# A change to a kernel

A Trainium2 kernel in raw Bass. Each change is traced through the code before it is run; then its result is given, and at the end why.

## The inputs

From the reference program:

~~~python
D_MODEL = 1024
BATCH = 1
SEQ = 256
DEPTH = 1
HEAD_DIM = 64
GRID_W = 64
NA_HEADS = 8
NA_WIN_ROWS = 8
NA_WIN_COLS = 16
NA_QCOL_BLOCK = 16
NA_KCOL_BLOCK = NA_QCOL_BLOCK + NA_WIN_COLS
DIL_CONFIGS = ((128, 1), (512, 4), (2048, 16))
DIL_HEADS_PER_GROUP = 4
DIL_N_GROUPS = len(DIL_CONFIGS)
DIL_QBLOCK = 64
ROT_DIM = HEAD_DIM // 4
ROPE_THETA = 500000.0
NA_WIDTH = NA_HEADS * HEAD_DIM
DIL_WIDTH = DIL_N_GROUPS * DIL_HEADS_PER_GROUP * HEAD_DIM
DIL_OUT_WIDTH = DIL_HEADS_PER_GROUP * HEAD_DIM
IN_WIDTH = 3 * NA_WIDTH + 3 * DIL_WIDTH + 2 * D_MODEL
PEER_HEADS = 8
PEER_NKEYS = 128
PEER_NEXPERTS = PEER_NKEYS * PEER_NKEYS
PEER_QDIM = 256
PEER_TOPK = 16
PEER_CHUNK = 256
PLE_DIM = 256
RMS_EPS = 1e-6
CHUNK = 64
Q_BLOCK = 128
MIX_WIDTH = D_MODEL
POOL_WIDTH = MIX_WIDTH // 2
POOL_WINDOWS = (2, 4, 8, 16)
POOL_GROUPS = len(POOL_WINDOWS)
POOL_GROUP_DIM = POOL_WIDTH // POOL_GROUPS
ATTN_WIDTH = MIX_WIDTH - POOL_WIDTH
DIFF_HEAD_DIM = 64
D_FF = 2816
EPS = 1e-6
def setup_inputs(seed=0):
    out = dict(first_inputs(seed))
    for name, value in second_inputs(seed + 1).items():
        if name != "x":
            out[name + "_2"] = value
    return out
def setup_inputs(seed=0):
    import zlib
    import numpy as np
    out = dict(_drawn_inputs(seed))
    spreads = {}
    factors = {'qk_norm_na': 3.072,
     'qk_norm_dil': 3.832,
     'norm_ple': 5.058,
     'lambda_q1_2': 2.919,
     'conv_b_2': 5.147,
     'pool_scale_2': 2.752,
     'attn_norm_g_2': 3.005,
     'norm_ffn_g_2': 3.534}
    for name, (base, spread) in spreads.items():
        noise = np.random.default_rng([zlib.crc32(name.encode()), seed]).standard_normal(out[name].shape)
        drawn = base * np.exp(spread * noise) if base else spread * noise
        out[name] = jnp.asarray(drawn.astype(out[name].dtype))
    for name, factor in factors.items():
        out[name] = (out[name] * factor).astype(out[name].dtype)
    return out
~~~

## The kernel

This version passes the check below. Parts that the changes do not touch are left out, as marked.

~~~python
import itertools
import math
from contextlib import ExitStack
import numpy as np
import concourse.bass as bass
from concourse import mybir
T = 256
NEG = -1.0e30
ROT_D = 16
NE = 128
TG = 32
W = T - TG
GROUPS = 128 // TG
NRAW = 4
NSPL = 3
# ... lines 16 to 33 left out
NC0 = _at
C1 = {}
_at = 0
for _n, _w in (("mna", 64), ("cosd", 256), ("sind", 256), ("mg0", 512), ("mg1", 256), ("mg2", 256)):
    C1[_n] = (_at, _w)
    _at += _w
NC1 = _at
C2 = {}
_at = 0
for _n, _w in (("mdf", 384), ("mean", 1536)):
    C2[_n] = (_at, _w)
    _at += _w
NC2 = _at
DENSE = (("w_in", 8, 30), ("wbna", 4, 8), ("gd", 8, 8), ("wbdil", 2, 8), ("gn", 8, 8), ("wout", 8, 8), ("wq", 8, 16),
         ("wple", 2, 8), ("wpg", 8, 8), ("w_in2", 8, 16), ("wo2", 8, 8), ("wup", 8, 44), ("wdn", 22, 8))
SLOT0 = {}
_at = 0
for _n, _k, _m in DENSE:
    SLOT0[_n] = _at
    _at += _k * _m // 8
NDENSE = _at
def load_order():
    order = [("D", i) for i in range(SLOT0["wple"])]
    order += [("U", u) for u in range(NE)] + [("V", v) for v in range(NE)]
    order += [("D", i) for i in range(SLOT0["wple"], NDENSE)]
    return order
NSLOT = len(load_order())
EXPERT = SLOT0["wple"]
AFTER = EXPERT + 2 * NE
# ... lines 63 to 68 stand in the diff
        return None
    return n - NSPL - (len(BEHIND) if AFTER + 4 <= n < AFTER + 4 + NSPL else 0)
def low_on_dve(n):
    if EXPERT + LISTED <= n <= AFTER:
        return True
    if n < EXPERT:
        return n in (1, 3, 5, 7, 9, 11, SLOT0["wout"] + 1, SLOT0["wout"] + 3, SLOT0["wq"] + 1, SLOT0["wq"] + 3)
    if AFTER <= n < SLOT0["wo2"] + 2 * NE:
        return n in [SLOT0["w_in2"] + 2 * NE + i for i in (1, 2, 3, 4)]
    return n % 2 == 1 and n >= AFTER
def peer_steps():
    u = 0
    while u < ROUTED:
        if u == ROUTED - 2:
            yield "turn", 0
        yield "u", u
        u += 1
    for m in range(W // 4):
        yield "g", m
        while (u - ROUTED) * (W // 4) < (m + 1) * BESIDE:
            yield "u", u
# ... lines 90 to 100 stand in the diff
            ahead += 1
        if j == NE // 2:
            yield "late", 0
        yield "v", j
def gather_slots():
    return {j * 107 // (TG - 1): j for j in range(TG)}
def first_steps():
    yield from (("pair", 0), ("lin", 2), ("qs", 0), ("qs", 1), ("lin", 3), ("qs", 2), ("lin", 4), ("qs", 3),
                ("lin", 5), ("qs", 4), ("lin", 6), ("tot", 0), ("qs", 5), ("lin", 7), ("qs", 6), ("va", 0), ("turn", 0),
                ("qs", 7), ("va", 1), ("stat", 0), ("va", 2), ("ft", 0), ("va", 3), ("fk", 0))
    for n in range(12):
        yield "ld", n
        yield "ev", n
        if n % 2 == 0 and n < 8:
            yield "sc", n // 2
        if n % 2 == 1 and 3 <= n <= 9:
            yield "tp", (n - 3) // 2
        if n % 2 == 0 and 4 <= n <= 10:
            yield "pv", (n - 4) // 2
        if n:
            yield "dq", n - 1
        yield "sp", n
        if n % 2 == 0 and n < 8:
            yield "ex", n // 2
        if n % 2 == 1 and n <= 7:
            yield "nm", n // 2
        if n == 0:
            yield "lam", 0
    yield from (("vd", 0), ("dq", 11), ("vd", 1), ("stat", 1), ("lam", 1), ("vd", 2), ("ft", 1), ("vd", 3), ("fk", 1),
# ... lines 130 to 145 left out
    yield from ((n, kk) for n in range(2) for kk in range(21))
    yield from ((0, 21), (1, 21))
    yield from ((n, kk) for n in range(2, 8) for kk in range(22))
# ... lines 149 to 170 left out
    def up(self, name, *keys, by=1):
        self.n[name] = self.n.get(name, 0) + by
        for k in keys:
            self.value[k] = (name, self.n[name])
        return self.sem(name), by
    def at(self, *key):
        if self.dry and key not in self.value:
            return None, 0
        name, n = self.value[key]
        return self.sem(name), n
# ... lines 181 to 183 left out
    def then_inc(self, *a):
        return self
# ... lines 186 to 193 left out
    def wait_ge(self, sem, v):
        if v > 0 and self.seen.get(id(sem), 0) < v:
            self.seen[id(sem)] = v
            self.e.wait_ge(sem, v)
def build(nc, A):
# ... lines 199 to 209 left out
    with ctx:
        K = Count(lambda name: ctx.enter_context(nc.semaphore(name)))
        up, at, place = K.up, K.at, K.place
# ... lines 213 to 221 left out
        SPL = top_.take("SPL", NSPL * 2048, f32r)
# ... lines 223 to 232 left out
        RS = top_.take("RS", 256)
        ar = Arena()
        HFt = ar.take("HF", 2048)
# ... lines 236 to 241 left out
        PS = ctx.enter_context(nc.psum_tensor("PS", [128, 4096], f32))
        XT = XTt.rearrange("p (c t) -> p c t", c=8)
        HF = HFt.rearrange("p (c t) -> p c t", c=8)
# ... lines 245 to 288 left out
        hrow, grow, erow = RS[:, 0:TG], RS[:, TG:2 * TG], RS[:, 2 * TG:3 * TG].bitcast(u32)
        ar = Arena()
        GB = ar.take("GB", NE * W).rearrange("p (i t) -> p i t", t=W)
# ... lines 292 to 347 left out
        fin = ar.take("fin", 2048).rearrange("p (c t) -> p c t", c=8)
# ... lines 349 to 357 left out
        def bank(i, w=512):
            return PS[:, 512 * i:512 * i + w]
        def psum(*key):
            return bank(place.get(key, 0))
# ... lines 362 to 369 left out
        def spl(n):
# ... lines 371 to 373 left out
            at_ = (n % NSPL) * 2048
# ... lines 375 to 378 left out
        RINGS = {"lin": (0, 1), "lin1": (0, 1, 2), "scr1": (3, 4, 5), "pv": (6,), "dtr": (2, 7, 6), "dsc": (4, 5, 3),
# ... lines 380 to 383 left out
                 "rs2": (6, 4, 5, 7), "wo": (0, 1, 4, 5), "end": (6,),
# ... lines 385 to 405 left out
        def walk(cur, nch, kch, split, evac, half=False, pair=False):
            for n in range(nch):
                for _ in range(kch):
                    cur[1] += 1
                    if cur[1] % 8 == 0:
                        if not (pair and n == 1):
                            split(cur[0] + NSPL)
                        if pair and n == 0:
                            split(cur[0] + NSPL + 1)
# ... lines 415 to 419 left out
        def walk_late(cur, split, evac):
            for n in range(8):
                evac(n)
                split(cur[0] + n + NSPL)
            cur[0] += 8
            cur[1] += 64
        def walk_down(cur, split, evac, done=()):
            for b, (n, kk) in enumerate(down_blocks()):
                if b % 8 == 7:
                    if cur[0] + NSPL not in done:
                        split(cur[0] + NSPL)
# ... lines 431 to 435 left out
        def sp_program(e):
# ... lines 437 to 445 left out
            for n in range(NSLOT):
# ... lines 447 to 464 left out
                if n == SLOT0["wq"] + NSPL + NRAW:
# ... lines 466 to 468 left out
                if n == EXPERT + NE + LATE + NSPL + NRAW:
# ... lines 470 to 475 left out
            for i in range(4):
                w.wait_ge(*at("hn", 5, 2 * i + 1))
# ... lines 478 to 480 left out
        def pe_program(e):
# ... lines 482 to 554 left out
            def warm_up():
                w.wait_ge(*at("cold"))
                for _ in range(14):
                    mm(bank(7)[:, 0:256], HF[:, 0, 0:128], HF[:, 0, :])
# ... lines 559 to 572 left out
            def norm_total(j):
                w.wait_ge(*at("sqsum", j))
                w.wait_ge(*at(*(("bank7", j) if j else ("cols",))))
                mm(bank(7 if j else 5)[:, 0:256], con("o1024").to_broadcast([128, 128]), HF[:, 0, :]).then_inc(
# ... lines 577 to 618 left out
            for what, i in first_steps():
# ... lines 620 to 626 left out
                elif what == "turn":
                    ps = take("scr1", "turn")
                    w.wait_ge(*at("rstd", 0))
                    for tt in range(2):
                        t = mm(ps[:, tt:tt + 1], RS[0:1, tt * 128:tt * 128 + 128], con("one")[0:1, :])
# ... lines 632 to 654 left out
                elif what == "lam":
                    if i == 0:
                        ps = take("scr1", "lam")
                        w.wait_ge(*at("lam2"))
                        mm(ps[:, 0:2], con("one").to_broadcast([128, 128]), lm[:, 0:2]).then_inc(
# ... lines 660 to 738 left out
            for what, i in peer_steps():
# ... lines 740 to 770 left out
                elif what == "v":
                    parts_v = [slot()]
                    w.wait_ge(*at("apart", i))
                    if i == NE - 2:
# ... lines 775 to 778 left out
                    if i == NE - 1:
# ... lines 780 to 783 left out
                    for c in (0, 1, 4, 5, 7, 6, 2, 3) if i == 0 else LAST_SUMS if i == NE - 1 else range(8):
# ... lines 785 to 787 left out
                        for v, (hi, lo) in zip(vs, parts_v):
                            s = asp[v % 4]
                            mm(o[:, 0:2 * W], hi[:, c, :], s[:, 0:2 * W], v == 0, False, True)
                            t = mm(o[:, 0:W], lo[:, c, :], s[:, 0:W], False, v == NE - 1, True)
                        if i == NE - 1:
                            t.then_inc(*up("pe_expert", ("vsum", c), *[("used", cur[0]), ("used", cur[0] - 1), ("v", i)] * (c == LAST_SUMS[-1])))
                    if i < NE - 1:
# ... lines 795 to 818 left out
            for what, i in second_steps():
# ... lines 820 to 825 left out
                elif what == "rT":
                    ps = take("scr3", "rT")
                    w.wait_ge(*at("rstd", 3))
                    for tt in range(2):
                        t = mm(ps[:, tt:tt + 1], RS[0:1, tt * 128:tt * 128 + 128], con("one")[0:1, :])
# ... lines 831 to 870 left out
            for h in range(4):
                ps = take("rs2", "rs2", h)
                w.wait_ge(*at("rs2"))
                for tt in range(2):
                    t = mm(ps[:, tt * 128:tt * 128 + 128], rs2[:, 4, tt, h:h + 1].to_broadcast([128, 128]), ident)
# ... lines 876 to 906 left out
            for c in (0, 7):
                w.wait_ge(*at(*(("sq", 5, 7) if c else ("sqsum", 5))))
                for tt in range(2):
                    t = mm(bank(7)[:, tt:tt + 1], HF[:, c, tt * 128:tt * 128 + 128], con("o1024"), c == tt == 0,
                           c == 7 and tt == 1, True)
            t.then_inc(*up("pe_norm", ("sums", 5, 7)))
            ps = take("end", "end")
            w.wait_ge(*at("rsF"))
            for tt in range(2):
                t = mm(ps[:, tt * 128:tt * 128 + 128], rsF[:, 2 + tt:3 + tt].to_broadcast([128, 128]), ident)
            t.then_inc(*up("pe_scale", ("full", "end")))
            assert cur[0] == NSLOT
        def act_program(e):
            w = Once(e)
            cur = [0, 0]
            def split(n):
                if n >= NSLOT:
                    return
                w.wait_ge(*at("raw", n))
                if n in BEHIND:
                    w.wait_ge(*at("apart", CLEARED))
                elif n >= NSPL:
                    w.wait_ge(*at("used", owner(n)))
                e.activation(spl(n)[0], raw(n), ACT.Copy).then_inc(*up("act_high", ("hi", n)))
# ... lines 931 to 933 left out
            def square(j, c):
                w.wait_ge(*at("xt", j, c))
                e.activation(HF[:, c, :], XT[:, c, :], ACT.Square).then_inc(*up("act_square", ("sq", j, c)))
            def gained(j, c):
                w.wait_ge(*at("xt", j, c))
                w.wait_ge(*at("cols"))
                e.activation(HX[j][:, 0, c, :], XT[:, c, :], ACT.Copy, scale=col(GAINS[j], c)).then_inc(
                    *up("act_norm", ("xhi", j, c)))
            def std(j, *keys):
                w.wait_ge(*at("sums", j, 7))
                w.wait_ge(*at("eps"))
                e.activation(RS, bank(7 if j else 5)[:, 0:256], ACT.Sqrt, bias=SM[:, 63:64]).then_inc(
                    *up("act_norm", ("std", j), *keys))
            def normed(j, c):
                w.wait_ge(*at("hn", j, c))
                e.activation(HS[:, 0, c, :], HF[:, c, :], ACT.Copy).then_inc(*up("act_norm", ("hhi", j, c)))
            def step():
                split(cur[0] + NSPL)
                cur[0] += 1
                cur[1] += 8
            def by_token(tag, pair, dst, factor, *key):
                w.wait_ge(*at("full", tag, pair))
                w.wait_ge(*at(*key))
                for tt in range(2):
                    e.activation(dst[:, tt], psum(tag, pair, tt)[:, 0:256], ACT.Copy, scale=factor[:, tt:tt + 1]).then_inc(
                        *up("act_copy", ("ev", tag, pair, tt)))
            def qk_chunk(i, tag, n, dst, gain):
                w.wait_ge(*at("full", tag, n))
                e.activation(dst, psum(tag, n)[:, 0:256], ACT.Copy, scale=col(gain)).then_inc(*up("act_qk", ("qkraw", i)))
# ... lines 963 to 975 left out
            def turned(tag, i, chunks):
                pt = turned_of(tag, i)
                for c in range(chunks):
# ... lines 979 to 983 left out
                    e.activation(pt[:, 2 * c:2 * c + 2, :], psum(tag, i, c).rearrange("p (j t) -> p j t", j=2),
                                 ACT.Copy).then_inc(*up("act_copy", ("probT", tag, i, c), ("ev", tag, i, c),
# ... lines 986 to 994 left out
            for what, i in first_steps():
                if what == "pair":
                    step()
                    step()
                    na_chunk(0)
                    na_chunk(1)
                elif what == "lin":
                    na_chunk(i)
                    step()
# ... lines 1004 to 1007 left out
                elif what == "turn":
                    w.wait_ge(*at("full", "turn"))
                    e.activation(rT0, psum("turn")[:, 0:2], ACT.Copy).then_inc(*up("act_copy", ("ev", "turn")))
                elif what == "stat":
# ... lines 1012 to 1016 left out
                    t.then_inc(*up("act_norm", ("sd", i), *[("bank7", "dl")] * i))
                    warm(ACT.Exp, 61)
                elif what in ("va", "vd"):
                    step()
# ... lines 1021 to 1027 left out
                    qk_chunk(8 + i, "qkd", i, qkd[:, i, :], "qdil" if i < 6 else "kdil")
                elif what == "sp":
                    step()
                elif what == "ex":
                    exps("na", 2 * i, 256, 0)
                    exps("na", 2 * i + 1, 256, 0)
                    if i == 3:
                        warm(ACT.Sqrt)
                elif what == "lam" and i == 0:
                    w.wait_ge(*at("full", "lam"))
                    e.activation(lm[:, 2:4], psum("lam")[:, 0:2], ACT.Exp).then_inc(*up("act_copy", ("ev", "lam")))
                elif what == "dex":
                    exps("dl", 2 * i, 768, 8)
                    exps("dl", 2 * i + 1, 768, 8)
                    if i == 1:
                        warm(ACT.Sigmoid)
                elif what == "dtp":
                    turned("dl", i, 3)
                elif what == "bna":
                    for n in (2 * i, 2 * i + 1):
                        w.wait_ge(*at("full", "bna", n))
                        e.activation(bnaS[:, n, :], psum("bna", n)[:, 0:256], ACT.Copy).then_inc(
                            *up("act_copy", ("ev", "bna", n)))
                    step()
                elif what in ("gd", "bdl"):
                    step()
                elif what == "sg":
                    w.wait_ge(*at("ev", "gd", 4 * i + 3))
                    e.activation(gates[:, 4 * i:4 * i + 4, :], gates[:, 4 * i:4 * i + 4, :], ACT.Sigmoid).then_inc(
# ... lines 1057 to 1065 stand in the diff
                        warm(ACT.Sqrt)
            def square_x(j):
                def f(n):
                    if n == 0 and j > 1:
                        warm(ACT.Sqrt)
                    if j < 5:
                        if n == 0:
                            w.wait_ge(*at(*(("ev", "bdl", 7) if j == 1 else ("ev", "nat", 3, 1))))
                        if n < 7:
                            ps = psum("out" if j == 1 else "wo", n)[:, 0:256]
                            w.wait_ge(*at("xnew", j, n))
                            e.activation(HX[j][:, 0, n, :], ps, ACT.Copy, scale=col(GAINS[j], n)).then_inc(
                                *up("act_norm", ("xhi", j, n)))
                            e.activation(XT[:, n, :], ps, ACT.Copy).then_inc(*up("act_x", ("xt", j, n)))
                            e.activation(HF[:, n, :], ps, ACT.Square).then_inc(*up("act_square", ("sq", j, n)))
                            return
                        gained(j, n)
                    square(j, n)
                    if j == 5:
                        e.activation(fin[:, n, :], XT[:, n, :], ACT.Copy, scale=col("nfin", n)).then_inc(
                            *up("act_norm", ("fin", n)))
                return f
            run(walk(cur, 8, 8, split, square_x(1), pair=True))
            def q_first(n):
                if n == 0:
                    std(1)
                if n < 8:
                    if n == 0:
                        w.wait_ge(*at("used", SLOT0["wout"] - 1))
                    normed(1, n)
            gq = walk(cur, 16, 8, split, q_first, pair=True)
            for n in range(17):
                next(gq, None)
                if n % 4 == 0 and n:
                    for a in range(2):
                        c4 = n // 4 - 1
                        w.wait_ge(*at("full", "sc", c4, a))
                        e.activation(Ssc[:, a, 4 * c4:4 * c4 + 4, :],
                                     psum("sc", c4, a).rearrange("p (c n) -> p c n", c=4),
                                     ACT.Copy).then_inc(*up("act_copy", ("ev", "sc", c4, a)))
            beside = gather_slots()
            def gelu(i):
                ps, t = psum("u", i)[:, 0:W], 4 * gates_before(i)
                if i >= ROUTED:
                    w.wait_ge(*at("usum", i))
                if t < W:
                    e.activation(GB[:, i, t:W], ps[:, t:W],
                                 ACT.Gelu).then_inc(*up("act_gelu", ("gelu", i), *[("ev", "u", i)] * (t == 0)))
                if t:
                    e.activation(ps[:, 0:t], ps[:, 0:t], ACT.Gelu).then_inc(*up("act_gelu", ("gelu", i)))
            def weighed(m):
                w.wait_ge(*at("marks", m))
                w.wait_ge(*at("ev", "t3", 1))
                for j in range(4):
                    q = e.activation(oh[m % 2][:, 1, j, :], oh[m % 2][:, 1, j, :], ACT.Copy,
                                     scale=T3f[:, 2, 4 * m + j:4 * m + j + 1])
                q.then_inc(*up("act_weigh", ("weighed", m)))
            for what, i in peer_steps():
# ... lines 1124 to 1130 stand in the diff
                        gelu(i)
                    else:
                        if i >= ROUTED + 2:
                            w.wait_ge(*at("usum", i - 2))
# ... lines 1135 to 1140 stand in the diff
                    if i == 6:
                        w.wait_ge(*at("hn", 1, 7))
                        e.activation(copies.rearrange("p c (g t) -> p c g t", g=GROUPS),
                                     HF[:, :, W:T].unsqueeze(2).to_broadcast([128, 8, GROUPS, TG]),
                                     ACT.Copy).then_inc(*up("act_copy", ("copies",)))
                    if i in (9, 10):
                        w.wait_ge(*at("full", "xrow", i - 9))
                        e.activation(xrow[:, 512 * (i - 9):512 * (i - 9) + 512], psum("xrow", i - 9),
                                     ACT.Copy).then_inc(*up("act_copy", ("ev", "xrow", i - 9)))
                elif what == "a":
                    w.wait_ge(*at("gated4", W // 4 - 1))
                    w.wait_ge(*at("ev", "u", i))
                    if i >= 4:
                        w.wait_ge(*at("v", i - 4))
                    e.activation(asp[i % 4][:, 0:W], GB[:, i, :], ACT.Copy).then_inc(*up("act_part", ("ahi", i)))
                elif what == "v":
                    if i == 0:
                        gelu(NE - 1)
                    if i < NE - 2:
                        split(cur[0] + NSPL)
                    cur[0] += 1
                    if i - 1 in beside:
                        j = beside[i - 1]
                        w.wait_ge(*at("dot", j))
                        e.activation(hrow[:, j:j + 1], hrow[:, j:j + 1], ACT.Gelu).then_inc(*up("act_row", ("hgelu", j)))
                        w.wait_ge(*at("hgelu", j))
                        e.activation(hrow[:, j:j + 1], hrow[:, j:j + 1], ACT.Copy,
                                     scale=grow[:, j:j + 1]).then_inc(*up("act_row", ("hrow", j)))
                    if i == NE - 8:
                        warm(ACT.Sqrt)
                    if i == NE - 16:
# ... lines 1172 to 1174 left out
                elif what == "g":
# ... lines 1176 to 1179 left out
                    e.activation(GB[:, n:NE, 4 * i:4 * i + 4],
                                 psum("g", i).rearrange("p (t i) -> p i t", t=4)[:, n:NE, :],
                                 ACT.Copy).then_inc(*up("act_gates", ("stored", i)))
# ... lines 1183 to 1186 left out
            w.wait_ge(*at("used", EXPERT + NE - 1))
# ... lines 1188 to 1216 left out
            def raw2(n):
                w.wait_ge(*at("full", "qk2", n))
                e.activation(qk2[:, n, :], psum("qk2", n)[:, 0:256], ACT.Copy).then_inc(*up("act_copy", ("raw2", n)))
            def by_token2(pair):
                by_token("nat", pair, (v2 if pair < 2 else pN)[:, :, (pair % 2) * 256:(pair % 2) * 256 + 256], rT, "ev", "rT")
            def mean(g):
                w.wait_ge(*at("full", "mean", g))
                e.activation(dT[:, g, :], psum("mean", g)[:, 0:256], ACT.Copy).then_inc(*up("act_copy", ("ev", "mean", g)))
            def pool_high(g):
                w.wait_ge(*at("full", "pl", g))
                e.activation(mixT[:, 0, g, :], psum("pl", g)[:, 0:256], ACT.Copy, scale=col("psc", g)).then_inc(
                    *up("act_high", ("plhi", g)))
            def head_high(h):
                w.wait_ge(*at("headed", h))
                e.activation(mixT[:, 0, 4 + h, :], psum("rs2", h)[:, 0:256], ACT.Copy).then_inc(*up("act_high", ("mixhi", h)))
            segs = ((0, 128), (128, 384))
            for what, i in second_steps():
                if what == "pair":
# ... lines 1235 to 1237 left out
                    step()
                    step()
                    warm(ACT.Exp, 61)
                elif what == "lin":
                    step()
                    raw2(i)
                elif what == "rT":
                    w.wait_ge(*at("full", "rT"))
                    e.activation(rT, psum("rT")[:, 0:2], ACT.Copy).then_inc(*up("act_copy", ("ev", "rT")))
# ... lines 1247 to 1258 left out
                elif what == "dt":
# ... lines 1260 to 1262 left out
                    e.activation(sb3[i % 2], psum("dt", i)[:, 0:384], ACT.Copy).then_inc(*up("act_copy", ("ev", "dt", i)))
                elif what == "nat" and i < 7:
                    step()
                    if i % 2:
                        by_token2(i // 2)
                elif what == "pv":
                    w.wait_ge(*at("full", "dp", i))
                    e.activation(osb[:, i, :], psum("dp", i)[:, 0:256], ACT.Copy).then_inc(*up("act_copy", ("osb", i)))
# ... lines 1271 to 1274 left out
                elif what == "heads":
                    w.wait_ge(*at("rs2a"))
                    w.wait_ge(*at("eps"))
                    e.activation(rs2[:, 3], rs2[:, 2], ACT.Sqrt, bias=SM[:, 63:64]).then_inc(*up("act_norm", ("rs2b",)))
# ... lines 1279 to 1281 left out
            step()
# ... lines 1283 to 1289 left out
            def up_evac(n):
# ... lines 1291 to 1296 left out
                if f >= 3:
                    w.wait_ge(*at("act", f - 3))
                for j in range(2):
                    c = f + 22 * j
                    t = e.activation(uv[:, j, :], pv[:, j, :], ACT.Identity, scale=col("cw2", c), bias=col("cb", c))
                t.then_inc(*up("act_conv", ("conv0", f)))
                if f < 21:
                    step()
                else:
                    split(DOWN + 4)
                w.wait_ge(*at("conv", f, 0))
                e.activation(uv[:, 0, :], uv[:, 0, :], ACT.Silu).then_inc(*up("act_conv", ("silu", f)))
                if 1 <= f < 9:
                    normed(4, f - 1)
            def act_high(f):
                w.wait_ge(*at("gated", f))
                e.activation(actT[:, 0, f, :], ub[f % 3][:, 0:256], ACT.Copy).then_inc(*up("act_conv", ("acthi", f)))
            step()
            step()
            std(4, ("bank7", 5))
            for f in range(22):
                if f < 21:
                    step()
                else:
                    split(DOWN + 3)
                if f:
                    act_high(f - 1)
                up_evac(2 * f + 1)
            act_high(21)
# ... lines 1326 to 1331 stand in the diff
            def split(n):
                if n < NSLOT and low_on_dve(n):
                    hi, lo = spl(n)
                    w.wait_ge(*at("hi", n))
                    e.tensor_tensor(lo, raw(n), hi.bitcast(f32), ALU.subtract).then_inc(*up("dve_low", ("lo", n)))
            def low_of(hi, lo, x, *keys):
                return e.tensor_tensor(lo, x, hi.bitcast(f32), ALU.subtract).then_inc(*up("dve_part", *keys))
            def parts(hi, lo, x, *keys):
                e.tensor_copy(hi, x).then_inc(*up("dve_part", ("phi", *keys[0])))
                w.wait_ge(*at("phi", *keys[0]))
                return low_of(hi, lo, x, *keys)
            def rstd(j):
                w.wait_ge(*at("std", j))
                e.reciprocal(RS, RS).then_inc(*up("dve_norm", ("rstd", j)))
                w.wait_ge(*at("rstd", j))
            def normed(j, c):
                e.scalar_tensor_tensor(HF[:, c, :], XT[:, c, :], col(GAINS[j], c), RS, ALU.mult,
                                       ALU.mult).then_inc(*up("dve_norm", ("hn", j, c)))
            def low(j, c):
                w.wait_ge(*at("hhi", j, c))
                e.tensor_tensor(HS[:, 1, c, :], HF[:, c, :], HS[:, 0, c, :].bitcast(f32),
                                ALU.subtract).then_inc(*up("dve_norm", ("hlo", j, c)))
            def gained(j, c):
                w.wait_ge(*at("xhi", j, c))
                w.wait_ge(*at("cols"))
                e.scalar_tensor_tensor(HX[j][:, 1, c, :], XT[:, c, :], col(GAINS[j], c), HX[j][:, 0, c, :].bitcast(f32),
                                       ALU.mult, ALU.subtract).then_inc(*up("dve_norm", ("xlo", j, c)))
            def sum_up(j, c):
                last = 7 if j < 5 else 6
                acc = bank(7 if j else 5)[:, 256:512]
                w.wait_ge(*at("sq", j, c))
                if c == 0:
                    if j:
                        w.wait_ge(*at("bank7", j))
                    e.tensor_copy(acc, HF[:, 0, :]).then_inc(*up("dve_norm", ("acc", j, 0)))
                else:
                    w.wait_ge(*at("acc", j, c - 1))
                    e.tensor_tensor(acc if c < last else HF[:, 0, :], acc, HF[:, c, :], ALU.add).then_inc(
                        *up("dve_norm", ("acc", j, c) if c < last else ("sqsum", j)))
            def scaled(tag, n, dst, j):
                w.wait_ge(*at("full", tag, n))
                w.wait_ge(*at("rstd", j))
                e.tensor_tensor(dst, psum(tag, n)[:, 0:256], RS, ALU.mult).then_inc(
# ... lines 1375 to 1377 left out
            e.memset(HF[:, 0, :], 1.0).then_inc(*up("dve_set", ("cold",)))
# ... lines 1379 to 1383 left out
            def step():
                split(cur[0] + NSPL)
                cur[0] += 1
                cur[1] += 8
# ... lines 1388 to 1412 left out
            for what, i in first_steps():
                if what == "pair":
                    step()
                    step()
                elif what in ("lin", "va", "vd", "sp"):
                    step()
                    if what == "lin" and i < 6:
                        c = 2 * i - 3
                        e.tensor_tensor(HF[:, c, :], XT[:, c, :], XT[:, c, :], ALU.mult).then_inc(
# ... lines 1422 to 1511 left out
                elif what == "bna":
                    step()
                elif what == "gd":
                    w.wait_ge(*at("full", "gd", i))
                    e.tensor_tensor(gates[:, i, :], psum("gd", i)[:, 0:256], RS, ALU.mult).then_inc(
                        *up("dve_merge", ("ev", "gd", i)))
                    step()
                elif what == "bdl":
# ... lines 1520 to 1524 left out
                    step()
                elif what == "gn":
                    ps = psum("gn", i)[:, 0:256]
                    w.wait_ge(*at("full", "gn", i))
                    e.tensor_tensor(ps, ps, RS, ALU.mult).then_inc(*up("dve_merge", ("gnraw", i)))
                    if i:
                        merged_low(i - 1)
                    step()
# ... lines 1533 to 1594 left out
            def look_up(a):
                for b in range(2):
                    ab = abf[:, b, a].unsqueeze(3).to_broadcast([128, 8, 16, 16])
                    io = con("iota")[:, 0:16].unsqueeze(1).unsqueeze(1).to_broadcast([128, 8, 16, 16])
# ... lines 1599 to 1603 left out
                for b in range(2):
                    iv = ixf[:, a].rearrange("p (h b) n -> p h b n", b=2)[:, :, b, :]
                    w.wait_ge(*at("eq", a, b))
                    e.tensor_tensor(eqs[b], eqs[b], iv.unsqueeze(2).to_broadcast([128, 8, 16, 16]),
# ... lines 1608 to 1614 left out
            def route():
# ... lines 1616 to 1622 left out
                for a in range(2):
# ... lines 1624 to 1626 left out
                    e.tensor_tensor(cv, tv[:, :, 0, 0:4].unsqueeze(3).to_broadcast([128, 8, 4, 16]),
                                    tv[:, :, 1, :].unsqueeze(2).to_broadcast([128, 8, 4, 16]),
                                    ALU.add).then_inc(*up("dve_pick", ("cand0", a)))
                    cv = cand[:, a, :, 64:112].rearrange("p h (i j) -> p h i j", i=12)
                    e.tensor_tensor(cv, tv[:, :, 0, 4:16].unsqueeze(3).to_broadcast([128, 8, 12, 4]),
                                    tv[:, :, 1, 0:4].unsqueeze(2).to_broadcast([128, 8, 12, 4]),
# ... lines 1633 to 1641 left out
                for a in range(2):
                    e.tensor_tensor(g_[:, a], scv[:, a], scv[:, a, :, 0:1].to_broadcast([128, 8, 16]),
# ... lines 1644 to 1672 left out
                for a in range(2):
                    e.tensor_tensor(g_[:, a], g_[:, a], ssum[:, 1, a].unsqueeze(2).to_broadcast([128, 8, 16]),
                                    ALU.mult).then_inc(*up("dve_pick", ("selected",)))
            def marks(m):
                if m >= 2:
                    w.wait_ge(*at("full", "g", m - 2))
                e.tensor_tensor(oh[m % 2], con("iota").unsqueeze(1).unsqueeze(1).to_broadcast([128, 2, 4, 128]),
                                T3f[:, 0:2, 4 * m:4 * m + 4].unsqueeze(3).to_broadcast([128, 2, 4, 128]),
# ... lines 1681 to 1727 left out
                    yield
                    w.wait_ge(*at("kq3", k))
                    e.scalar_tensor_tensor(dst, kq, -p2, dst, ALU.mult, ALU.add).then_inc(*up("dve_angle", ("kq4", k)))
                    yield
                    w.wait_ge(*at("kq4", k))
                    e.scalar_tensor_tensor(dst, kq, -p3, dst, ALU.mult, ALU.add).then_inc(*up("dve_angle", ("kq5", k)))
                    yield
                    w.wait_ge(*at("kq5", k))
                    if quarter:
                        e.tensor_scalar(dst, dst, math.pi / 2, None, ALU.add).then_inc(*up("dve_angle", ("kq6", k)))
                        yield
                        w.wait_ge(*at("kq6", k))
                    e.tensor_scalar(dst, dst, pi_, -pi_, ALU.min, ALU.max).then_inc(*up("dve_angle", ("angle", k)))
                    yield
            routing, turning, beside = route(), angles(), gather_slots()
            for _ in range(4):
                next(routing)
            for what, i in peer_steps():
                if what == "turn":
                    run(routing)
                    for a in range(2):
                        w.wait_ge(*at("full", "t3", a))
                        e.tensor_copy(T3f[:, :, a * 128:a * 128 + 128],
                                      psum("t3", a)[:, 0:384].rearrange("p (b t) -> p b t", b=3)).then_inc(
                            *up("dve_turn", ("ev", "t3", a)))
                    w.wait_ge(*at("ev", "t3", 1))
                    w.wait_ge(*at("full", "xrow", 1))
                    marks(0)
                    w.wait_ge(*at("selected"))
# ... lines 1757 to 1763 stand in the diff
                    if i >= ROUTED:
                        ps = psum("u", i)[:, 0:W]
                        w.wait_ge(*at("ulow", i))
                        e.tensor_tensor(ps, ps, ulow[i % 2], ALU.add).then_inc(*up("dve_sum", ("usum", i)))
# ... lines 1768 to 1773 stand in the diff
                    if i < NE - 2:
                        split(cur[0] + NSPL)
                    cur[0] += 1
                    if i in beside:
                        j = beside[i]
                        w.wait_ge(*at("urow", j))
                        w.wait_ge(*at("ev", "xrow", 1))
                        u_ = urow[j % 2]
                        e.scalar_tensor_tensor(u_, u_, 1.0, xrow, ALU.mult, ALU.mult,
                                               accum_out=hrow[:, j:j + 1]).then_inc(*up("dve_row", ("dot", j)))
                    if i - 2 in beside:
                        j = beside[i - 2]
                        w.wait_ge(*at("vrow", j))
                        w.wait_ge(*at("hrow", j))
                        if j == 0:
                            t = e.tensor_scalar(yrow, vrow[0], hrow[:, 0:1], None, ALU.mult)
                        else:
                            w.wait_ge(*at("yrow", j - 1))
                            t = e.scalar_tensor_tensor(yrow, vrow[j % 2], hrow[:, j:j + 1], yrow, ALU.mult, ALU.add)
                        t.then_inc(*up("dve_row", ("yrow", j)))
                    if i >= NE // 2:
                        next(turning, None)
                elif what == "g":
                    if i < W // 4 - 2:
                        marks(i + 2)
                    if i:
                        gated(i - 1)
                elif what == "a":
                    w.wait_ge(*at("ahi", i))
# ... lines 1803 to 1824 left out
            def pg_add(n):
                if n < 8:
                    w.wait_ge(*at("full", "pg", n))
                    e.tensor_tensor(pg[:, n, :], psum("pg", n)[:, 0:256], RS, ALU.mult).then_inc(
# ... lines 1829 to 1843 left out
            walk_late(cur, lambda n: split(n) if n < SLOT0["w_in2"] + 2 * NE + 2 else None, pg_add)
# ... lines 1845 to 1848 left out
            split(SLOT0["w_in2"] + 2 * NE + 2)
            segs = ((0, 128), (128, 384))
            for what, i in second_steps():
                if what == "pair":
                    rstd(3)
                    step()
                    rp = bank(7)[:, 256:512]
                    e.tensor_copy(rp, RS).then_inc(*up("dve_rotate", ("rstd_bank",)))
# ... lines 1857 to 1861 left out
                    step()
                elif what in ("lin", "nat"):
                    step()
# ... lines 1865 to 1938 left out
            for f in range(22):
                uv = ub[f % 3].rearrange("p (j t) -> p j t", j=2)
                pv = psum("up", f).rearrange("p (j t) -> p j t", j=2)
                if f == 0:
                    split(cur[0] + NSPL)
                    split(cur[0] + NSPL + 1)
                    rstd(4)
                if 2 * f < PLAIN:
                    w.wait_ge(*at("full", "up", f))
                    e.tensor_tensor(pv, pv, RS.unsqueeze(1).to_broadcast([128, 2, 256]),
                                    ALU.mult).then_inc(*up("dve_conv", ("scaled", f)))
                for _ in range(2):
                    if f < 21:
                        split(cur[0] + 2 + NSPL)
                    cur[0] += 1
                    cur[1] += 8
                if f == 21:
                    split(DOWN + 3)
                if f:
                    act_low(f - 1)
                w.wait_ge(*at("conv0", f))
                for j in range(2):
                    c = f + 22 * j
                    e.scalar_tensor_tensor(uv[:, j, 1:256], pv[:, j, 0:255], col("cw1", c), uv[:, j, 1:256], ALU.mult,
                                           ALU.add).then_inc(*up("dve_conv", ("conv1", f, j)))
                    w.wait_ge(*at("conv1", f, j))
                    e.scalar_tensor_tensor(uv[:, j, 2:256], pv[:, j, 0:254], col("cw0", c), uv[:, j, 2:256], ALU.mult,
                                           ALU.add).then_inc(*up("dve_conv", ("conv", f, j), *[("ev", "up", f)] * j))
                w.wait_ge(*at("silu", f))
                w.wait_ge(*at("conv", f, 1))
                e.tensor_tensor(uv[:, 0, :], uv[:, 0, :], uv[:, 1, :], ALU.mult).then_inc(*up("dve_conv", ("gated", f)))
            act_low(21)
# ... lines 1971 to 1977 stand in the diff
                                psum("end")[:, 0:256].unsqueeze(1).to_broadcast([128, 2, 256]), ALU.mult).then_inc(
                    *up("dve_norm", ("hn", 5, c + 1)))
        def pool_program(e):
            w = Once(e)
            cur = [0, 0]
            def split(n):
                if n < NSLOT and not low_on_dve(n):
                    hi, lo = spl(n)
                    w.wait_ge(*at("hi", n))
                    e.tensor_tensor(lo, raw(n), hi.bitcast(f32), ALU.subtract).then_inc(*up("pool_low", ("lo", n)))
            for n in range(NSPL):
                split(n)
            def biased(h):
                w.wait_ge(*at("c1"))
                w.wait_ge(*at("nab", h // 4))
                b = bias[:, 384 * h:384 * h + 384].rearrange("p (r c) -> p r c", r=6)
                e.tensor_tensor(b, b, c1v["mna"].unsqueeze(1).to_broadcast([128, 6, 64]), ALU.add).then_inc(
                    *up("pool_bias", ("biased", h)))
            for what, i in first_steps():
                if what in ("pair", "lin", "va", "sp", "vd", "bna", "gd", "bdl", "gn"):
                    for _ in range(2 if what == "pair" else 1):
                        split(cur[0] + NSPL)
                        cur[0] += 1
                        cur[1] += 8
                    if what == "lin" and i >= 4:
                        biased(i - 4)
                    elif what == "va":
                        biased(4 + i)
            run(walk(cur, 8, 8, split, nothing, pair=True))
# ... lines 2007 to 2013 left out
                    w.wait_ge(*at("yrow", j - 2))
                e.indirect_dma_start(vrow[j % 2], None, A["ev"].rearrange("a b c -> (a b) c"), rows_).then_inc(
                    *up(f"vrow{j % 2}", ("vrow", j), by=16))
            for what, i in peer_steps():
                if what in "uv":
                    split(cur[0] + NSPL)
                    cur[0] += 1
                if (what, i) == ("u", ROUTED + 12):
                    w.wait_ge(*at("erow"))
                    gather(0)
                if (what, i) == ("v", 0):
                    w.wait_ge(*at("used", EXPERT + NE - 1))
                    for j in range(1, TG):
                        gather(j)
            run(walk(cur, 8, 2, split, nothing))
            run(walk(cur, 8, 8, split, nothing, pair=True))
            run(walk(cur, 16, 8, split, nothing, pair=True))
            run(walk(cur, 8, 8, split, nothing, pair=True))
            def up_normed(n):
                f = n // 2
                if f < 8:
                    w.wait_ge(*at("rstd", 4))
                    e.tensor_tensor(HF[:, f, :], XT[:, f, :], RS, ALU.mult).then_inc(*up("pool_norm", ("xr", f)))
                    w.wait_ge(*at("xr", f))
                    e.tensor_scalar(HF[:, f, :], HF[:, f, :], col(GAINS[4], f), None, ALU.mult).then_inc(
                        *up("pool_norm", ("hn", 4, f)))
                if 2 <= f < 10:
                    w.wait_ge(*at("hhi", 4, f - 2))
                    e.tensor_tensor(HS[:, 1, f - 2, :], HF[:, f - 2, :], HS[:, 0, f - 2, :].bitcast(f32),
# ... lines 2043 to 2048 stand in the diff
        top_keys = len(K.value)
        block = ctx.enter_context(nc.Block())
        @block.tensor
        def _(eng):
            pe_program(eng)
        @block.scalar
        def _(eng):
            act_program(eng)
        @block.vector
        def _(eng):
            dve_program(eng)
        @block.gpsimd
        def _(eng):
            pool_program(eng)
        @block.sync
        def _(eng):
            sp_program(eng)
        assert len(K.value) == top_keys
def _blocks(w, order=None, wide=(), blocks=None):
    k, n = w.shape
    b = w.reshape(k // 128, 128, n // 128, 128).transpose(2, 0, 1, 3)
    if order is not None:
        b = b[np.asarray(list(order))]
    if wide:
        b = b.copy()
        for c in wide:
            pair = b[c:c + 2].transpose(1, 0, 2, 3).reshape(2, k // 128, 128, 128).copy()
            b[c:c + 2] = pair
    b = b.reshape(-1, 128, 128)
# ... lines 2078 to 2141 left out
    up = f("w_up_2")[0]
# ... lines 2143 to 2201 left out
~~~

## The check

Each version is built for the chip and then run in the instruction-level simulator with its race detector on. The run must end, and the outputs must be finite and agree with the reference within bounds. A version can fail by a data race, a semaphore race, a deadlock, NaN or inf, wrong values, a read of memory that it has not written, or a refusal by the build. The simulator fills memory that was never written with NaN and refuses most reads of bytes that still belong to an earlier tile.

## Change 1, to the kernel above

~~~diff
--- before.py
+++ after.py
@@ -63,6 +63,7 @@
 DOWN = SLOT0["wdn"] + 2 * NE
 BEHIND = range(AFTER + 1, AFTER + 4)
 CLEARED = 80
+SUMS_FIRST = NE - 5
 LAST_SUMS = (7, 0, 1, 2, 3, 4, 5, 6)
 def owner(n):
     if n in BEHIND:
@@ -90,11 +91,11 @@
             u += 1
     ahead = 0
     while u < NE:
-        if u >= NE - 4:
+        yield "u", u
+        u += 1
+        if u > NE - 4:
             yield "a", ahead
             ahead += 1
-        yield "u", u
-        u += 1
     for j in range(NE):
         while ahead < min(j + 4, NE):
             yield "a", ahead
@@ -1057,9 +1058,12 @@
                         *up("act_copy", ("sgd", i)))
                 elif what == "gn":
                     ps = psum("gn", i)[:, 0:256]
+                    if i == 6:
+                        step()
                     w.wait_ge(*at("gnraw", i))
                     e.activation(ps, ps, ACT.Sigmoid).then_inc(*up("act_copy", ("sgn", i)))
-                    step()
+                    if i != 6:
+                        step()
                     w.wait_ge(*at("mixed", i))
                     e.activation(mrg[:, 0, i, :], ps, ACT.Copy).then_inc(*up("act_high", ("mhi", i)))
                     if i == 7:
@@ -1124,7 +1128,8 @@
                 if what == "u":
                     if i == ROUTED - 1:
                         weighed(0)
-                    split(cur[0] + NSPL)
+                    if i < SUMS_FIRST:
+                        split(cur[0] + NSPL)
                     cur[0] += 1
                     w.wait_ge(*at("full", "u", i))
                     if i < ROUTED:
@@ -1135,6 +1140,8 @@
                         e.activation(ulow[i % 2], psum("u", i)[:, 256:256 + W], ACT.Copy).then_inc(*up("act_copy", ("ulow", i)))
                         if i > ROUTED:
                             gelu(i - 1)
+                    if i >= SUMS_FIRST:
+                        split(cur[0] - 1 + NSPL)
                     if i == ROUTED - 12:
                         w.wait_ge(*at("shifted"))
                         e.activation(sel[:, 2], sel[:, 2], ACT.Exp).then_inc(*up("act_exp", ("expg",)))
@@ -1326,6 +1333,8 @@
             walk_down(cur, split, square_x(5), (DOWN + 3, DOWN + 4))
             w.wait_ge(*at("sums", 5, 7))
             e.activation(rsF[:, 0:2], bank(7)[:, 0:2], ACT.Sqrt, bias=SM[:, 63:64]).then_inc(*up("act_norm", ("std", 5)))
+            w.wait_ge(*at("full", "end"))
+            e.activation(RS, psum("end")[:, 0:256], ACT.Copy).then_inc(*up("act_norm", ("factor",)))
         def dve_program(e):
             w = Once(e)
             cur = [0, 0]
@@ -1757,7 +1766,8 @@
                     chosen()
                     marks(1)
                 elif what == "u":
-                    split(cur[0] + NSPL)
+                    if i < SUMS_FIRST:
+                        split(cur[0] + NSPL)
                     cur[0] += 1
                     if i >= LISTED - NSPL and (i - LISTED + NSPL) % 3 != 1:
                         next(routing, None)
@@ -1768,6 +1778,8 @@
                         gated_u(i - 1)
                         if gates_before(i) == W // 4 > gates_before(i - 1):
                             gated(W // 4 - 1)
+                    if i >= SUMS_FIRST:
+                        split(cur[0] - 1 + NSPL)
                 elif what == "v":
                     if i == 0:
                         gated_u(NE - 1)
@@ -1971,7 +1983,7 @@
             walk_down(cur, split, last_residual, (DOWN + 3,))
             w.wait_ge(*at("std", 5))
             e.reciprocal(rsF[:, 2:4], rsF[:, 0:2]).then_inc(*up("dve_norm", ("rsF",)))
-            for c in range(0, 8, 2):
+            for c in range(0, 6, 2):
                 w.wait_ge(*at("fin", c + 1))
                 w.wait_ge(*at("full", "end"))
                 e.tensor_tensor(HF[:, c:c + 2, :], fin[:, c:c + 2, :],
@@ -2043,6 +2055,10 @@
                                     ALU.subtract).then_inc(*up("pool_norm", ("hlo", 4, f - 2)))
             run(walk(cur, 44, 8, split, up_normed, True))
             walk_down(cur, split, nothing)
+            w.wait_ge(*at("fin", 7))
+            w.wait_ge(*at("factor"))
+            e.tensor_tensor(HF[:, 6:8, :], fin[:, 6:8, :], RS.unsqueeze(1).to_broadcast([128, 2, 256]), ALU.mult).then_inc(
+                *up("pool_norm", ("hn", 5, 7)))
         for program in (pe_program, act_program, dve_program, pool_program, sp_program):
             program(Dry())
         K.again()
~~~

### Trace

1. Hunks in order.
   - `SUMS_FIRST = NE - 5` is 123.
   - `peer_steps` yields `("a", ahead)` after `("u", u)` in the closing loop.
   - ACT `gn`, i = 6: `step()` goes ahead of the `gnraw` wait.
   - ACT and DVE `u`: for i >= 123 the `split` goes to the end of the step.
   - ACT end: waits `("full","end")`, copies bank 6 columns 0-255 into `RS`, increments `act_norm` as `("factor",)`.
   - DVE end: the last loop covers c = 0, 2, 4.
   - Pool end: writes `HF[:, 6:8, :]` from `fin` and `RS`, increments `pool_norm` as `("hn",5,7)`.

2. `peer_steps`. The old loop gave a0 u124 a1 u125 a2 u126 a3 u127. The new one tests `u > NE - 4` after the increment: u = 124 becomes 125 and passes. The order is u124 a0 u125 a1 u126 a2 u127 a3. Four parts are still ahead before `v` 0, so the `min(j + 4, NE)` loop starts from the same count. Every printed engine loop draws from this one generator.

3. Can an `a` now wait on something later? ACT `a` i waits `gated4` 55, `("ev","u",i)` for i = 0..3, and no `v` because i < 4. DVE `a` waits `("ahi", i)`. ACT issues a0 after u124, whose own wait inside `gelu(123)` is `usum` 123, which DVE issued at u123. DVE reaches a0 after issuing `usum` 124, and ACT at u125 needs only that. Moving `a` later only relaxes the wait on `gated4`. No cycle forms.

4. Deferred splits, first trip, i = 122 then 123. At 122 both engines split EXPERT+125 at the head, as before. At 123 `cur[0]` is already incremented, so `split(cur[0] - 1 + NSPL)` names EXPERT+126, the slot named before. ACT at u123 waits `full` u123 (PE needs slots up to EXPERT+123, split at u120), writes `ulow`, and runs `gelu(122)` waiting `usum` 122. DVE issued that after its u122 split, whose `hi` came from the head of ACT's u122. Then ACT splits EXPERT+126, waiting `used` EXPERT+123, which PE's u123 supplies.

5. Middle trip, i = 125. DVE first waits `ulow` 125, issues `usum` 125, then `gated_u(124)`, then waits `hi` EXPERT+128. ACT issues `ulow` 125, then `gelu(124)` on `usum` 124, which DVE issued at u124 ahead of its deferred split, then `hi` EXPERT+128. No wait points backward. Last trip, i = 127: the split is EXPERT+130, and `v` 0 continues with EXPERT+131. Neither reaches `BEHIND` at AFTER+1.

6. Does the move change semaphore meaning? Each `up` counter stays with one engine (`act_high`, `dve_low`), and the values are assigned by replaying the same program under `Dry`, so every wait carries the new count. Pool's split leaves these slots alone because `low_on_dve` covers EXPERT+LISTED to AFTER. The values of LISTED and ROUTED are left out.

7. `gn` i = 6. Is there a cycle? The slot in use is wout-2, so the split is wout+1, waiting `used` wout-2, which PE's sixth gate matmuls release. The wait that follows, `gnraw` 6, depends on the same matmuls through `full`. DVE issues `gnraw` 6 before its own `step`. In `act_high`, `hi` still precedes `mhi` 6. The `gn` PSUM ring is left out; nothing printed makes PE's sixth group need ACT's sixth sigmoid. Closed on the printed lines.

8. ACT's write of `RS`: who still reads it? DVE multiplies by `RS` in the `up` loop; those precede `rsF` in DVE's FIFO, and ACT waits `full end`, which PE raises after `rsF`. Pool reads `RS` for `xr`; its later `("hn",4,f)` was waited on by ACT in `normed(4, f-1)`. PE's reads of row 0 belong to much earlier phases that lead to this point. The write is ordered.

9. Pool's final multiply. Operands `fin[:, 6:8]`, the broadcast `RS` and `HF` are all SBUF fp32, so the no-PSUM rule for GpSimd holds; `biased` already uses a broadcast operand there. `fin` 6 precedes `fin` 7 on ACT. `HF` 7 is read by PE's sums matmuls before `full end`; `HF` 6 is read by DVE's `sum_up` before `rsF`. `w.wait_ge(*at("factor"))` therefore covers both older readers and the new `RS` bytes.

10. Output waits. SP waits `("hn",5,2*i+1)` for 1, 3, 5, 7. DVE raises 1, 3, 5 in `dve_norm`; Pool raises 7 in `pool_norm`. Each pair has one writer and nothing is left unwritten. The product is the same `fin` times factor, and the factor copied through fp32 `RS` keeps its value.

11. Bank 6. After `full end`, ACT reads `psum("end")` for `factor` while DVE reads the same columns for c = 0, 2, 4. Nothing orders the two. Both wake on the same PE increment, so overlap is likely. The Trainium skill's PSUM page says that even two reads by ScalarE and VectorE on one bank and quadrant raise `PSUM_COLLISION` on silicon. As memory accesses both are reads, and PE's write of the bank precedes both. Whether the simulator's detector counts read against read is not settled by the printed lines.

12. Weighing. No cycle, missing writer, stale value or illegal operand was found. The one open risk is the pair of concurrent bank 6 reads, which would be a bank conflict if read pairs are counted; bytes and values are unaffected in the simulator. The riskiest new write, ACT into `RS`, is closed by `w.wait_ge(*at("full", "end"))`, and Pool's use by the `factor` wait. The forecast is a pass, with a bank conflict as the main alternative.

Verdict before the run: it passes the check (chance of passing: 64 in 100).

### Result

The version failed with a data race.

~~~text
PsumBankConflict: PSUM bank conflict (core 0): Activation READ(PS) and the earlier DVE READ(PS) both use PSUM bank 6, partitions 0-31, and nothing orders them: the earlier instruction is DVE instruction #1668 and engine Activation is only synchronized with DVE instructions through #1665.
Prior Instruction I-16847 : DVE TensorTensor out=[dt.float32@HF_set+1024:[[2048, 128], [1, 512]]] in=[dt.float32@fin_set+1024:[[2048, 128], [1, 512]], dt.float32@PS_set+3072:[[4096, 128], [0, 2], [1, 256]]] op=AluOpType.mult  update:S[s_dve_norm]++1
Current Instruction I-13513 : ACT Activation wait:S[s_pe_scale]>=15 out=[dt.float32@RS_set:[[256, 128], [1, 256]]] in=[dt.float32@PS_set+3072:[[4096, 128], [1, 256]], 0, 1, 0] func=ActivationFunctionType.Copy  update:S[s_act_norm]++1
~~~

## Trying a fix

Step 11 found it: ACT I-13513, the `factor` copy, and DVE #1668, the c = 4 multiply, both read bank 6 after `full end`. DVE #1665 is the last one ordered. Making DVE multiply from `RS` after `factor` leaves ACT the only reader.

~~~diff
--- before.py
+++ after.py
@@ -1986,7 +1986,7 @@
             for c in range(0, 6, 2):
                 w.wait_ge(*at("fin", c + 1))
-                w.wait_ge(*at("full", "end"))
+                w.wait_ge(*at("factor"))
                 e.tensor_tensor(HF[:, c:c + 2, :], fin[:, c:c + 2, :],
-                                psum("end")[:, 0:256].unsqueeze(1).to_broadcast([128, 2, 256]), ALU.mult).then_inc(
+                                RS.unsqueeze(1).to_broadcast([128, 2, 256]), ALU.mult).then_inc(
                     *up("dve_norm", ("hn", 5, c + 1)))
         def pool_program(e):
~~~

All four final multiplies now read `RS`, and only ACT reads bank 6. The `factor` wait orders DVE after ACT's write and, through ACT's wait for `full end`, after PE's reads of `HF`. No cycle arises, because `rsF` is issued before DVE waits for `factor`. DVE and Pool only share reads of `RS`, and write separate chunks of `HF`. The remaining risk is a later fault that the conflict hid, which seems small this near the end. Chance of passing: 92 in 100.

The patched version passed the check.

The run confirms that making DVE wait for `factor` and read `RS` in place of bank 6 removes the conflict, with the Pool multiply kept; the patched version was not run on a chip. This cures the fault. DVE's three final multiplies can no longer overlap the ACT copy. Leaving DVE on `psum("end")` behind the same `factor` wait would also order the reads, but that form was not run. The change's other hunks passed together, so none is proven alone.

## Why change 1 failed

The deciding rule, from the Trainium skill's PSUM page, is that two engines on one bank and quadrant must be ordered, reads against reads included. Before the change only DVE read this bank's final factor, behind PE's increment. A chip would be exposed too: the page reports that such reads raise `PSUM_COLLISION` and mostly return wrong data. This kernel on a chip: not run.

The trace in hindsight. Step 11 found the place, saw that "Nothing orders the two" and cited the skill's warning, but left the detector's rule open. Step 12 then forecast a pass with the conflict as the main alternative, and that forecast was wrong. The assumption that a read pair might be exempt went unsupported; the printed lines already showed that neither engine waits on the other.

Steps 8, 9 and 10 agree with the run of the patched version, which keeps ACT's write of `RS`, Pool's multiply and the split of the output increments.

To carry over. When a change gives a second engine an access to a PSUM bank and quadrant that another engine already uses, look for waits that order the two accesses, directly or through a third engine. A shared wait on the PE write orders neither read against the other, and the PSUM page counts two reads of one bank and quadrant at the same time as a collision.
